# A change to a kernel

A Trainium2 kernel in Tile. Each change is traced through the code before it is run; then its result is given, and at the end why.

## The inputs

From the reference program:

~~~python
D_MODEL = 2048
BATCH = 1
SEQ = 256
DEPTH = 2
PLE_DIM = 256
D_FF = 4 * D_MODEL
EPS = 1e-6
NEG = -1e30
FORCE_BONUS = 1e6
LRU_WIDTH = D_MODEL // 2
LRU_HEADS = 16
LRU_HEAD_DIM = LRU_WIDTH // LRU_HEADS
CONV_WIDTH = 4
LRU_C = 8.0
POOL_WIDTH = D_MODEL // 2
POOL_WINDOWS = (2, 4, 8, 16)
POOL_GROUPS = len(POOL_WINDOWS)
POOL_GROUP_DIM = POOL_WIDTH // POOL_GROUPS
AB_IN = 2 * LRU_WIDTH + POOL_WIDTH
AB_MIX = LRU_WIDTH + POOL_WIDTH
N_HEADS = 16
HEAD_DIM = D_MODEL // N_HEADS
N_KV = 4
HPG = N_HEADS // N_KV
KV_WIDTH = N_KV * HEAD_DIM
CMP_LEN = 32
CMP_STRIDE = 16
CMP_HIDDEN = 512
SEL_LEN = 64
SEL_TOPN = 16
WINDOW = 512
N_BRANCH = 3
Q_BLOCK = 32
C_MIX = N_HEADS * HEAD_DIM
C_IN = C_MIX + 6 * KV_WIDTH + N_BRANCH * N_HEADS
N_EVEN = (DEPTH + 1) // 2
N_ODD = DEPTH // 2
kernel_name = 'hybrid_rglru_pool_nsa'
~~~

The reference program's inputs, by name, type and shape:

~~~text
x: float32 [1, 256, 2048]
p: float32 [2, 1, 256, 256]
ln_mix_g: float32 [2, 2048]
ab_w_in: float32 [1, 2048, 3072]
ab_conv_w: float32 [1, 4, 1024]
ab_conv_b: float32 [1, 1024]
ab_w_rgate: float32 [1, 16, 64, 64]
ab_b_rgate: float32 [1, 1024]
ab_w_igate: float32 [1, 16, 64, 64]
ab_b_igate: float32 [1, 1024]
ab_lambda: float32 [1, 1024]
ab_pool_w: float32 [1, 4, 256, 256]
ab_pool_scale: float32 [1, 1024]
ab_w_out: float32 [1, 2048, 2048]
c_w_in: float32 [1, 2048, 5168]
c_cmp_pos_k: float32 [1, 32, 128]
c_cmp_w1_k: float32 [1, 32, 128, 512]
c_cmp_w2_k: float32 [1, 512, 128]
c_cmp_pos_v: float32 [1, 32, 128]
c_cmp_w1_v: float32 [1, 32, 128, 512]
c_cmp_w2_v: float32 [1, 512, 128]
c_w_out: float32 [1, 2048, 2048]
ln_mlp_g: float32 [2, 2048]
mlp_w_up: float32 [2, 2048, 8192]
mlp_w_down: float32 [2, 8192, 2048]
ln_ple_g: float32 [2, 2048]
ple_w_gate: float32 [2, 2048, 2048]
ple_w_proj: float32 [2, 256, 2048]
ln_final_g: float32 [2048]
~~~

## The kernel

This version passes the check below. Parts that the changes do not touch are left out, as marked.

~~~python
from contextlib import ExitStack
import numpy as np
import concourse.bass as bass
import concourse.tile as tile
from concourse import mybir
from concourse._compat import with_exitstack
F32 = mybir.dt.float32
F32R = mybir.dt.float32r
AF = mybir.ActivationFunctionType
OP = mybir.AluOpType
P = 128
T = 256
D = 2048
KD = D // P
FF = 8192
NH = 16
NKV = 4
HD = 128
NC = 15
EPS = 1e-6
MASK = 1.0e33
LOWEST = -3.0e38
GELU_C = 0.7978845608028654
GELU_S = 0.044715 ** 0.5
QSCALE = HD ** -0.5
SLOPES = [2.0 ** (-0.5 * (h + 1)) for h in range(NH)]
WINDOWS = (2, 4, 8, 16)
KCAT = 528
G_MIX, G_MLP, G_PLE = 0, 32, 64
V_CONV, V_CONVB, V_BR, V_BI, V_LAM, V_POOL = 0, 32, 40, 48, 56, 64
def host_consts():
    ident = np.eye(P, dtype=np.float32)
    p = np.arange(P)[:, None]
    dmat = np.full((P, 272 + KCAT), MASK, np.float64)
    def put(at, i, keys):
        d = (i * P + p) - keys[None, :]
        dmat[:, at:at + len(keys)] = np.where(d >= 0, d, MASK)
# ... lines 38 to 47 left out
    t = np.arange(T)
    inv = np.stack([1.0 / np.minimum(t[:16] + 1, w) for w in WINDOWS])
    inv = np.broadcast_to(inv[None], (P, 4, 16))
    rowok = (np.arange(P) >= 31).astype(np.float32)[:, None]
    f = lambda a: np.ascontiguousarray(a, dtype=np.float32)
    return {"ident": ident, "dmat": f(dmat), "invc": f(inv), "rowok": f(rowok)}
def host_layout(i):
    col = lambda v: np.asarray(v).reshape(-1, P).T
    feat = lambda v: np.asarray(v).T.reshape(-1, P, T).transpose(1, 0, 2)
    c = np.ascontiguousarray
    def tiles(w):
        w = np.asarray(w)
        n = min(4, w.shape[0] // P)
        return w.reshape(-1, n, P, w.shape[1] // 512, 512).transpose(3, 0, 2, 1, 4)
    def blocks(w):
        w = np.asarray(w)
        return w.reshape(w.shape[0] // T, 2, P, 2, 2, 512).transpose(3, 0, 2, 1, 4, 5).reshape(
            2, w.shape[0] // T, P, 4, 512)
    put = {
        "x": c(np.asarray(i["x"][0]).reshape(2, P, D).transpose(1, 0, 2)),
        "xT": c(feat(i["x"][0])),
        "pT": c(np.stack([feat(v[0]) for v in i["p"]])),
        "gfin": c(np.asarray(i["ln_final_g"])[None]),
        "gains": c(np.concatenate([col(i[n]) for n in ("ln_mix_g", "ln_mlp_g", "ln_ple_g")], 1)),
# ... lines 72 to 80 left out
    for n in ("mlp_w_down", "ple_w_gate", "ple_w_proj"):
        put[n] = c(np.stack([blocks(w) for w in i[n]]))
    put["mlp_w_up"] = c(np.stack([np.stack([blocks(np.asarray(w)[:, q * D:(q + 1) * D]) for q in range(4)])
                                  for w in i["mlp_w_up"]]))
    for n in ("c_cmp_w1_k", "c_cmp_w1_v"):
# ... lines 86 to 88 left out
    put["ab_pool_w"] = c(np.asarray(i["ab_pool_w"][0]).reshape(4, 2, P, T).transpose(2, 0, 1, 3))
    for n in ("ab_w_rgate", "ab_w_igate"):
        put[n] = c(np.asarray(i[n][0]).reshape(8, 2, 64, 64).transpose(1, 2, 0, 3))
    return put
@with_exitstack
def trunk(ctx: ExitStack, tc: tile.TileContext, a: dict, out: bass.AP):
    nc = tc.nc
    pool = lambda name, bufs, **kw: ctx.enter_context(tc.tile_pool(name=name, bufs=bufs, **kw))
    cp = pool("cp", 1)
    bigp = pool("bigp", 6)
    rawp = pool("rawp", 3)
    hip = pool("hip", 4)
    lop = pool("lop", 4)
    sm = pool("sm", 2)
    psp = pool("psp", 8, space=bass.MemoryType.PSUM)
    ctx.enter_context(tc.manual_schedule())
    act, dve, pe = nc.scalar, nc.vector, nc.tensor
    def bank():
        return psp.tile([P, 512], F32, name="ps")
    def big(dt=F32R, shape=(P, 8, 512)):
        return bigp.tile(list(shape), dt, name="big")
    def utile():
        return sm.tile([P, 4, T], F32, name="u", bufs=1)
    def ttile():
        return sm.tile([P, T], F32, name="t", bufs=12)
    def bc(x, n):
        return x[:, None, :].to_broadcast([P, n, x.shape[-1]])
    gains = cp.tile([P, 96], F32, name="gains")
    h = cp.tile([P, 2, D], F32, name="h")
    ssq = cp.tile([P, 2, 4], F32, name="ssq")
    rs = cp.tile([P, 4, 2], F32, name="rs")
    jk = cp.tile([P, 512], F32, name="jk")
    vecs = cp.tile([P, 72], F32, name="vecs")
    posT = cp.tile([P, 64], F32, name="posT")
    rowok = cp.tile([P, 1], F32, name="rowok")
    ident = cp.tile([P, P], F32, name="ident")
    ones = cp.tile([P, P], F32, name="ones")
    epsb = cp.tile([P, 1], F32, name="epsb")
    acc = cp.tile([P, T], F32, name="acc")
    nc.gpsimd.memset(ones, 1.0)
    nc.gpsimd.memset(epsb, EPS)
    warm = cp.tile([P, 1], F32, name="warm")
    act.activation(warm, epsb, AF.Exp)
    nc.sync.dma_start(gains, a["gains"])
    xT = big(F32, (P, KD, T))
    def load_x(k0, k1):
        nc.sync.dma_start(xT[:, k0:k1, :], a["xT"][:, k0:k1, :])
# ... lines 136 to 139 left out
    LOOK, AHEAD, SUMS = 3, 3, 4
    def emit_dma(u):
        ld = loads[u]
        ld["raw"] = rawp.tile([P, 4, 512], F32, name="raw")
        nk, w = ld["nk"], ld["w"]
        if u >= 4:
            nc.sync.dma_start(ld["raw"][:, :nk, :w], ld["src"])
            return
        for k, n in ((0, 1), (1, 1), (2, 2)) if u == 0 else ((0, 2), (2, 2)):
            load_x(4 * u + k, 4 * u + k + n)
            nc.sync.dma_start(ld["raw"][:, k:k + n, :w], ld["src"][:, k:k + n, :])
    def dmas(upto):
        while state["dma"] < len(loads) and state["dma"] <= upto:
            emit_dma(state["dma"])
            state["dma"] += 1
    def emit_sum(s):
        if "add" in halves[s]:
            u = halves[s]["at"][0]
            dmas(u)
            halves[s]["src"] = halves[s]["add"](loads[u]["raw"])
    def emit_hi(s):
        u, k0, nk = halves[s]["at"]
        dmas(u + AHEAD - 1)
        w = loads[u]["w"]
        if "add" not in halves[s]:
            at = k0 if isinstance(k0, slice) else slice(k0, k0 + nk)
            halves[s]["src"] = loads[u]["raw"][:, at, :w]
        halves[s]["hi"] = hip.tile([P, 2, 512], F32R, name="hi")
        for k in (slice(0, 1), slice(1, nk)) if s == 0 else (slice(0, nk),):
            act.activation(halves[s]["hi"][:, k, :w], halves[s]["src"][:, k, :], AF.Copy)
    def emit_lo(s):
        lo = halves[s]["lo"] = lop.tile([P, 2, 512], F32R, name="lo")
        src = halves[s]["src"]
        nk, w = src.shape[1], src.shape[2]
        for k in (slice(0, 1), slice(1, nk)) if s == 0 else (slice(0, nk),):
            dve.tensor_tensor(lo[:, k, :w], src[:, k, :], halves[s]["hi"][:, k, :w].bitcast(F32), op=OP.subtract)
    def splits(which, upto):
        while state[which] < len(halves) and state[which] <= upto:
            {"sum": emit_sum, "hi": emit_hi, "lo": emit_lo}[which](state[which])
            state[which] += 1
    def add_load(src, fns):
        nk, w = src.shape[1], src.shape[2]
        u = len(loads)
        loads.append({"src": src, "nk": nk, "w": w})
        for n, fn in enumerate(fns):
            halves.append({"at": (u, 2 * n, min(2, nk - 2 * n))})
            steps.append(("w", len(halves) - 1, fn))
    def add_blocks(src, parts):
        u = len(loads)
        loads.append({"src": src, "nk": 4, "w": 512})
        for k0, nk, add, fn in parts:
            halves.append({"at": (u, k0, nk)} if add is None else {"at": (u, k0, nk), "add": add})
            steps.append(("w", len(halves) - 1, fn))
    def add_hook(fn):
        steps.append(("h", None, fn))
    def after(n, fn):
        later.setdefault(state["step"] + n, []).append(fn)
    def stages(n, fns, at=0, every=1.0):
        for j in range(n):
            for i, f in enumerate(fns):
                after(at + int(j * every) + i, lambda f=f, j=j: f(j))
    def run():
# ... lines 202 to 222 left out
    def linear(w, c0, groups, X, done, order=None, packed=()):
        nk = w.shape[3]
        K = w.shape[1] * nk
        order = order or range(K)
        j0 = 0
        for G in groups:
            box = {}
            def half(hi, lo, j0=j0, G=G, n0=0, box=box):
# ... lines 231 to 233 left out
                for kk in range(2):
                    x = X(order[n0 + kk])
                    first, last = n0 + kk == 0, n0 + kk == K - 1
                    for j in range(G):
                        cols = slice(j * P, (j + 1) * P)
                        if j0 in packed:
                            b = box["b"][j // 2][:, (j % 2) * T:(j % 2 + 1) * T]
                            mm = ((hi, 0), (hi, T), (lo, 0))
                            for n, (wt, x0) in enumerate(mm):
                                pe.matmul(b, lhsT=wt[:, kk, cols], rhs=x[:, x0:x0 + T], start=first and n == 0 and j % 2 == 0,
                                          stop=last and n == 2, skip_group_check=True)
# ... lines 245 to 258 left out
    class Sums:
        def __init__(self, banks):
            self.banks, self.packed, self.t = banks, banks.packed, {}
        def copy(self, j):
            if not self.packed:
                self.t[j] = ttile()
                act.activation(self.t[j], self.banks[j][:, T:], AF.Copy)
        def psum(self, j):
            return self.banks[j // 2][:, (j % 2) * T:(j % 2 + 1) * T]
        def add(self, j, dst=None):
            if self.packed:
                self.t[j] = ttile()
            dst = self.t[j] if dst is None else dst
            if self.packed:
                dve.tensor_copy(dst, self.psum(j))
            else:
                dve.tensor_tensor(dst, self.banks[j][:, :T], self.t[j], op=OP.add)
        def times(self, j, r, dst=None):
            if self.packed:
                self.t[j] = ttile()
                src = self.psum(j)
            else:
                self.add(j)
                src = self.t[j]
            dve.tensor_tensor(self.t[j] if dst is None else dst, src, r, op=OP.mult)
    def square(k):
        t = acc if k == 0 else ttile()
        act.activation(t, xT[:, k, :], AF.Square)
        return t
    def sum_up(k, t):
        if k:
            dve.tensor_tensor(acc, acc, t, op=OP.add)
    def rstd_first(st, key, at):
        std = ttile()
        def first():
            b = bank()
            pe.matmul(b[:, :T], lhsT=ones, rhs=acc, start=True, stop=True)
            act.activation(std, b[:, :T], AF.Sqrt, scale=1.0 / D, bias=epsb)
        def second():
            st[key] = sm.tile([P, T], F32, name="rstd", bufs=2)
            dve.reciprocal(st[key], std)
        after(at, first)
        after(at + 1, second)
    MS, R2, RSTD, HALF = (rs[:, i, :] for i in range(4))
    def mean_square():
        dve.tensor_reduce(MS, ssq, axis=mybir.AxisListType.X, op=OP.add)
    def r2_of():
        mean_square()
        dve.tensor_scalar(R2, MS, 1.0 / D, EPS, op0=OP.mult, op1=OP.add)
        dve.reciprocal(R2, R2)
    def rstd_of():
        mean_square()
        act.activation(RSTD, MS, AF.Sqrt, scale=1.0 / D, bias=epsb)
        dve.reciprocal(RSTD, RSTD)
        dve.tensor_scalar(HALF, RSTD, 0.5, None, op0=OP.mult)
    def spread(st, key):
        dg = ttile().rearrange("p (t n) -> p t n", n=P)
        for t in range(2):
            dve.tensor_scalar(dg[:, t], ident, RSTD[:, t:t + 1], None, op0=OP.mult)
        b = bank()
        pe.matmul(b[:, :T], lhsT=ones, rhs=dg.rearrange("p t n -> p (t n)"), start=True, stop=True)
        st[key] = sm.tile([P, T], F32, name="rstd", bufs=2)
        act.activation(st[key], b[:, :T], AF.Copy)
    def new_x(n=16):
        ts = []
        def X(k):
            while len(ts) <= k // 8:
                ts.append(big())
            return ts[k // 8][:, k % 8, :]
        X.tiles = ts
        return X
    def split_hi(dst, src, **kw):
        act.activation(dst[:, :T], src, AF.Copy, **kw)
    def split_lo(dst, src):
        dve.tensor_tensor(dst[:, T:], src, dst[:, :T].bitcast(F32), op=OP.subtract)
    W = lambda name, l=0: a[name][l]
    X0 = new_x()
    Y = new_x()
    ab = {}
    l0 = ExitStack()
    lp = l0.enter_context(tc.tile_pool(name="lp", bufs=1))
    invc = lp.tile([P, 4, 16], F32, name="invc")
    bdr = lp.tile([P, 2, 8, P], F32, name="bdr")
    nc.gpsimd.memset(bdr, 0.0)
    def load0():
        after(3, lambda: nc.scalar.dma_start(vecs, a["vecs"]))
        for i, n in enumerate(("ab_w_rgate", "ab_w_igate")):
            for s in range(2):
                after(5 + 2 * i + s, lambda i=i, s=s, n=n: nc.scalar.dma_start(
                    bdr[s * 64:(s + 1) * 64, i, :, s * 64:(s + 1) * 64], a[n][s]))
        after(10, lambda: nc.scalar.dma_start(invc, a["invc"]))
        after(11, lambda: load_pw(0))
        after(20, lambda: nc.scalar.dma_start(h, a["x"]))
        for n, (to, of) in enumerate(((posT, "posT"), (rowok, "rowok"), (ident, "ident"))):
            after(24 + 2 * n, lambda to=to, of=of: nc.scalar.dma_start(to, a[of]))
    def load_pw(q):
        ab["pw"] = lp.tile([P, 2, 2, T], F32, name="pw")
        for i in range(2):
            nc.scalar.dma_start(ab["pw"][:, i], a["ab_pool_w"][:, 2 * q + i])
    def start_x():
        squares = {}
        def early(k):
            gk = gains[:, k:k + 1]
            split_hi(X0(k), xT[:, k, :], scale=gk)
            dve.scalar_tensor_tensor(X0(k)[:, T:], xT[:, k, :], gk, X0(k)[:, :T].bitcast(F32),
                                     op0=OP.mult, op1=OP.subtract)
        def sq(k):
            squares[k] = square(k)
# ... lines 367 to 375 left out
    def lru_consts():
        gp = nc.gpsimd
        lam = vecs[:, V_LAM:V_LAM + 8]
        v = cp.tile([P, 8, 8], F32, name="lrus")
# ... lines 380 to 394 left out
        c = ab["c"] = cp.tile([P, 3, 8], F32, name="lruc")
        for i, f in enumerate((-8.0, -16.0, 8.0)):
            gp.tensor_scalar(c[:, i, :], sp, f, None, op0=OP.mult)
    def lru_done(g):
        def done(j0, banks):
            if g == 0:
                rstd_first(ab, "rstd", at=2)
                s1, s2 = big(F32, (P, 16, T)), big(F32, (P, 16, T))
                ab["hl"], ab["pool"] = s1[:, :8, :], [s1[:, 8 + 4 * i:12 + 4 * i, :] for i in range(2)]
                ab["tmp"] = [s2[:, 4 * i:4 * i + 4, :] for i in range(4)]
            xc_, a_, m_, t_ = ab["tmp"]
# ... lines 406 to 411 left out
            def put(j):
                ts.times(j, ab["rstd"], xr(j))
            def last_tap(j):
                act.activation(xc(j), xr(j), AF.Identity, scale=vec(V_CONV + 24, j), bias=vec(V_CONVB, j))
            def conv(j):
                for s in range(1, 4):
                    dve.scalar_tensor_tensor(xc(j)[:, s:], xr(j)[:, :T - s], vec(V_CONV + 8 * (3 - s), j),
                                             xc(j)[:, s:], op0=OP.mult, op1=OP.add)
                b = box[j] = bank()
                for i in range(2):
                    pe.matmul(b[:, i * T:(i + 1) * T], lhsT=bdr[:, i, 4 * g + j, :], rhs=xc(j), start=True,
                              stop=True, skip_group_check=True)
            def gates(j):
                b = box.pop(j)
                act.activation(a_[:, j, :], b[:, :T], AF.Sigmoid, bias=vec(V_BR, j))
                act.activation(t_[:, j, :], b[:, T:], AF.Sigmoid, bias=vec(V_BI, j))
            def gated(j):
                dve.tensor_tensor(xc(j), t_[:, j, :], xc(j), op=OP.mult)
            def decay(j):
                r = a_[:, j, :]
                act.activation(m_[:, j, :], r, AF.Tanh, scale=col(2, j))
                act.activation(t_[:, j, :], r, AF.Exp, scale=col(1, j))
                act.activation(r, r, AF.Exp, scale=col(0, j))
            def grown(j):
                dve.scalar_tensor_tensor(m_[:, j, :], t_[:, j, :], 1.0, m_[:, j, :], op0=OP.add, op1=OP.mult)
            def root():
                act.activation(m_, m_, AF.Sqrt)
            def scan(j):
                dve.tensor_tensor(m_[:, j, :], m_[:, j, :], xc(j), op=OP.mult)
                dve.tensor_tensor_scan(xr(j), a_[:, j, :], m_[:, j, :], 0.0, op0=OP.mult, op1=OP.add)
# ... lines 442 to 446 left out
    def pool_done(q):
        def done(j0, banks):
            ts = Sums(banks)
            bufs = ab["pool"]
            box = {"src": None}
            def scale(j):
                if j == 0:
                    box["u"] = box["src"] = utile()
                ts.times(j, ab["rstd"], box["u"][:, j, :])
            def level(lev):
                t0 = 2 if lev == 2 * q + 2 else 0
                sh = 1 << (lev - 1)
                src, dst = box["src"], bufs[lev % 2]
                dve.tensor_tensor(dst[:, t0:, sh:], src[:, t0:, sh:], src[:, t0:, :T - sh], op=OP.add)
                dve.tensor_copy(dst[:, t0:, :sh], src[:, t0:, :sh])
                box["src"] = dst
            def mean(half):
                win = 2 * q + half
                s = bufs[(win + 1) % 2][:, 2 * half:2 * half + 2, :]
                z = box["u"][:, 2 * half:2 * half + 2, :]
                e = ttile()[:, :32].rearrange("p (t n) -> p t n", n=16)
                dve.tensor_tensor(e, s[:, :, :16], bc(invc[:, win, :], 2), op=OP.mult)
                dve.tensor_tensor(e, e, z[:, :, :16], op=OP.subtract)
                dve.scalar_tensor_tensor(z, s, 1.0 / WINDOWS[win], z, op0=OP.mult, op1=OP.subtract)
                dve.tensor_copy(z[:, :, :16], e)
            def mix(half):
                b = box["b%d" % half] = bank()
                z = box["u"]
                for jc in range(2):
                    for it in range(2):
                        pe.matmul(b[:, jc * T:(jc + 1) * T], lhsT=ab["pw"][:, half, it, jc * P:(jc + 1) * P],
                                  rhs=z[:, 2 * half + it, :], start=(it == 0), stop=(it == 1),
                                  skip_group_check=True)
                if half == 1 and q == 0:
                    load_pw(1)
            def mixed_hi(half):
                for jc in range(2):
                    k = 2 * (2 * q + half) + jc
                    split_hi(Y(8 + k), box["b%d" % half][:, jc * T:(jc + 1) * T], scale=vecs[:, V_POOL + k:V_POOL + k + 1])
            def mixed(half):
                for jc in range(2):
                    k = 2 * (2 * q + half) + jc
                    dve.scalar_tensor_tensor(Y(8 + k)[:, T:], box["b%d" % half][:, jc * T:(jc + 1) * T],
                                             vecs[:, V_POOL + k:V_POOL + k + 1], Y(8 + k)[:, :T].bitcast(F32),
                                             op0=OP.mult, op1=OP.subtract)
# ... lines 492 to 497 left out
    def gelu_square(x, tmp):
        act.activation(tmp, x, AF.Square, scale=GELU_S)
    def gelu_inner(x, tmp):
        dve.scalar_tensor_tensor(tmp, tmp, 1.0, x, op0=OP.add, op1=OP.mult)
# ... lines 502 to 506 left out
            def put(j):
                ts.times(j, ab["rstd"])
                t1[j] = ttile()
            def product(j):
                dve.scalar_tensor_tensor(t1[j], t1[j], 1.0, ts.t[j], op0=OP.add, op1=OP.mult)
                dve.scalar_tensor_tensor(t1[j], t1[j], 0.5, ab["hl"][:, 4 * q + j, :], op0=OP.mult, op1=OP.mult)
            def split(j):
                split_hi(y(j), t1[j])
                split_lo(y(j), t1[j])
# ... lines 516 to 523 left out
    PLAIN, OWNR = (("Q2", "P3"), ("P4", "C4")), ("Q1", "Q5", "P7", "P6")
    ph = {}
    ph["close"] = lambda: ph["mp"].close()
    def begin():
        ph["B"], ph["sets"] = [], 0
    def tools():
        mp = ph["mp"] = ExitStack()
        pool_ = mp.enter_context(tc.tile_pool(name="mp", bufs=1))
# ... lines 532 to 535 left out
        S = big()
        one = pool_.tile([P, 2, 4, T], F32R, name="s1")
# ... lines 538 to 541 left out
        ph["pT"] = pool_.tile([P, 2, 512], F32R, name="pT")
    def slot():
        ph["nT"] += 1
        return ph["T"][ph["nT"] % 3]
    def wtiles():
        return utile().rearrange("p a b -> p (a b)").rearrange("p (n c) -> p n c", c=512), ph["w2"]
# ... lines 548 to 556 left out
        def acc_of(r):
            while len(B) <= roles[r]:
                B.append(bank())
            return B[roles[r]]
        def product(r, x, hi, lo, n, end):
            b = acc_of(r)
            x_hi, x_lo = x
            pe.matmul(b, lhsT=x_hi, rhs=hi[:, n, :], start=r not in begun, stop=False, skip_group_check=True)
            pe.matmul(b, lhsT=x_lo, rhs=hi[:, n, :], start=False, stop=False, skip_group_check=True)
            pe.matmul(b, lhsT=x_hi, rhs=lo[:, n, :], start=False, stop=end, skip_group_check=True)
            begun.add(r)
        def A(p, k, t):
            x = X(2 * p + k)
            return x[:, t * P:(t + 1) * P], x[:, T + t * P:T + (t + 1) * P]
        def plain(p, k):
            def fn(hi, lo):
                for n in range(2):
                    for t in range(2):
                        product(PLAIN[t][n], A(p, k, t), hi, lo, n, k == 1 and p == order[-1])
                if k == 1 and p == order[-1]:
                    post(w.get("w"), [[acc_of(PLAIN[t][n]) for n in range(2)] for t in range(2)])
            return fn
        def own_fns(p):
            def sx(x):
                v = ph["S"][S][p][:, x - 1, :]
                return v[:, :P], v[:, P:]
            def first(raw):
                t = w["t"] = slot()
                dve.tensor_tensor(t, raw[:, 0::3, :], raw[:, 1:2, :].to_broadcast([P, 2, 512]), op=OP.add)
                return t
            def second(raw):
                t = slot()
                dve.tensor_tensor(t[:, 0], w["t"][:, 0], raw[:, 3], op=OP.add)
                dve.tensor_tensor(t[:, 1], t[:, 0], raw[:, 2], op=OP.add)
                return t
            def fn(*what):
                def f(hi, lo):
                    for n, (r, x) in enumerate(what):
                        product(r, x() if callable(x) else sx(x), hi, lo, n, False if r in PLAIN[0] + PLAIN[1] else p == last[r])
                    if p == owned[-1] and what[0][0] == "P6":
                        for d, g in enumerate((out1, out2, out3)):
                            after(d, g)
                return f
# ... lines 600 to 603 left out
        def out1():
            w1, w2 = w["w"] = wtiles()
            for to, r in ((w1[:, 0], "Q1"), (w2[:, 0], "P7"), (w2[:, 1], "Q5")):
                act.activation(to, acc_of(r), AF.Copy)
            dve.tensor_tensor(w1[:, 1], acc_of("P6"), w1[:, 0], op=OP.subtract)
        def out2():
            w1, w2 = w["w"]
            dve.scalar_tensor_tensor(w2[:, 0], w2[:, 0], -1.0, w1[:, 1], op0=OP.mult, op1=OP.subtract)
            dve.tensor_tensor(w1[:, 1], w1[:, 1], w2[:, 1], op=OP.subtract)
        def out3():
            w1, w2 = w["w"]
            dve.scalar_tensor_tensor(w2[:, 1], w2[:, 0], -1.0, w2[:, 1], op0=OP.mult, op1=OP.subtract)
        def column(p, n):
            def fn(hi, lo):
                for k in range(2):
                    for t in range(2):
                        product(PLAIN[t][n], A(p, k, t), hi, lo, k, k == 1 and p == order[-1])
                if p == order[-1]:
                    splits("lo", state["step"] + 2)
                    by_n(n, [acc_of(PLAIN[t][n]) for t in range(2)])
            return fn
# ... lines 625 to 640 left out
    def scratch(banks, i):
        return banks[i % 2][i // 2].rearrange("p (j t) -> p j t", t=T)
    def turn(banks, i, of):
        b = scratch(banks, i)
        for j in range(2):
            for t in range(2):
                pe.transpose(b[:, j, t * P:(t + 1) * P], of(t, i // 2, (2 * i + j) % 4), ident)
    def s_sums(n, a11, a12, a21, a22):
        f = slot().rearrange("p a b -> p (a b)")[:, :n * 512].rearrange("p (i s c) -> p i s c", s=4, c=P)
        for o, x, y, op in ((0, a22, a21, OP.subtract), (1, f[:, :, 0], a11, OP.add),
                            (2, a21, a11, OP.subtract), (3, a12, f[:, :, 1], OP.subtract)):
            dve.tensor_tensor(f[:, :, o], x, y, op=op)
        return f
    TWO, THREE = ((2, 3), (0, 1, 4, 5, 2, 6, 3, 7)), ((1, 2, 3), (0, 4, 1, 5, 2, 6, 3, 7))
# ... lines 655 to 657 left out
            def wide(t):
                ht = h[:, t, n2 * 1024:(n2 + 1) * 1024].rearrange("p (n c) -> p n c", c=512)
                if r is None:
                    dve.tensor_tensor(ht, ht, w[t], op=OP.add)
                else:
                    dve.scalar_tensor_tensor(ht, w[t], r[:, t:t + 1], ht, op0=OP.mult, op1=OP.add)
            def adds(n):
                for t in range(2):
                    if r is None:
                        dve.tensor_tensor(hb(t, n), hb(t, n), banks[t][n], op=OP.add)
                    else:
                        dve.scalar_tensor_tensor(hb(t, n), banks[t][n], r[:, t:t + 1], hb(t, n), op0=OP.mult, op1=OP.add)
# ... lines 670 to 683 left out
    def x_after(n2, banks, X, gi, sx=None, at=0):
        hb = lambda t, n: h[:, t, n2 * 1024 + n * 512:n2 * 1024 + (n + 1) * 512]
        gain = lambda k: gains[:, gi + k:gi + k + 1]
        def squares(n):
            for t in range(2):
                act.activation(jk, hb(t, n), AF.Square, accum_out=ssq[:, t, 2 * n2 + n:2 * n2 + n + 1])
        def back(n):
            for i in (2 * n, 2 * n + 1):
                turn(banks, i, lambda t, n, c: hb(t, n)[:, c * P:(c + 1) * P])
        def high(i):
            for j in range(2):
                k = 8 * n2 + 2 * i + j
                split_hi(X(k), scratch(banks, i)[:, j], scale=gain(k))
        def low(i):
            for j in range(2):
                k = 8 * n2 + 2 * i + j
                dve.scalar_tensor_tensor(X(k)[:, T:], scratch(banks, i)[:, j], gain(k), X(k)[:, :T].bitcast(F32),
                                         op0=OP.mult, op1=OP.subtract)
        def keep(which):
            fx = box["fx"] = box.get("fx") or wtiles()
            for x, i in enumerate(which):
                for j in range(2):
                    act.activation(fx[len(which) - 1][:, x, j * T:(j + 1) * T], scratch(banks, i)[:, j], AF.Copy,
                                   scale=gain(2 * i + j))
        def sums(which):
            fx = box["fx"][len(which) - 1][:, :len(which)].rearrange("p i (j t) -> p i j t", t=T)
            f = s_sums(len(which), *(fx[:, :, j, t * P:(t + 1) * P] for t in range(2) for j in range(2)))
            S = ph["S"][sx][which]
            act.activation(S[:, :, :, :P], f, AF.Copy)
            after(1, lambda: dve.tensor_tensor(S[:, :, :, P:], f, S[:, :, :, :P].bitcast(F32), op=OP.subtract))
# ... lines 714 to 725 left out
    def out_sets(w, order, Y, X, gi, mid):
        for n2 in range(2):
            if n2:
                add_hook(mid)
                add_hook(tools)
            mm_set(lambda p, n2=n2: w[n2][p], order, Y, h_out(n2, None, X, gi, 0))
    def ple_load(l):
        pst = utile()[:, :2, :]
        nc.scalar.dma_start(pst, a["pT"][l])
        def split():
            for k in range(2):
                split_hi(ph["pT"][:, k, :], pst[:, k, :])
                split_lo(ph["pT"][:, k, :], pst[:, k, :])
        after(4, split)
    def mlp(l, X, Xn):
        H = new_x()
        def up_out(q, n2):
            def post(w, banks):
                W = w or wtiles()
                def adds(n):
                    for t in range(2):
                        if w:
                            dve.tensor_tensor(W[t][:, n], banks[t][n], W[t][:, n], op=OP.add)
                def relu(n):
                    for t in range(2):
                        act.activation(W[t][:, n], W[t][:, n] if w else banks[t][n], AF.Relu)
                    for t in range(2):
                        act.activation(W[t][:, n], W[t][:, n], AF.Square)
                def back(n):
                    for i in (2 * n, 2 * n + 1):
                        turn(banks, i, lambda t, n, c: W[t][:, n, c * P:(c + 1) * P])
                def high(i):
                    k = 2 * i
                    act.activation(Hs[n2][:, k:k + 2, :T], scratch(banks, i), AF.Copy)
                def low(i):
                    k = 2 * i
                    dve.tensor_tensor(Hs[n2][:, k:k + 2, T:], scratch(banks, i), Hs[n2][:, k:k + 2, :T].bitcast(F32),
                                      op=OP.subtract)
                def sums(which):
                    v = [W[t][:, len(which) - 1].rearrange("p (i j c) -> p i j c", j=2, c=P)[:, 2 - len(which):] for t in range(2)]
                    f = s_sums(len(which), v[0][:, :, 0], v[0][:, :, 1], v[1][:, :, 0], v[1][:, :, 1])
                    for x, i in enumerate(which):
                        after(1, lambda x=x, i=i: s_back(i, f[:, x]))
                        after(2, lambda i=i: s_split(i))
                def s_back(i, f):
                    b = scratch(banks, i).rearrange("p j (s n) -> p (j s) n", n=P)
                    for o in range(4):
                        pe.transpose(b[:, o], f[:, o], ident)
                def s_split(i):
                    b = scratch(banks, i).rearrange("p j (s n) -> p (j s) n", n=P)
                    S = ph["S"][1][i]
                    act.activation(S[:, :, :P], b, AF.Copy)
                    dve.tensor_tensor(S[:, :, P:], b, S[:, :, :P].bitcast(F32), op=OP.subtract)
                for n in range(2):
                    after(n, lambda n=n: (adds(n), relu(n)))
# ... lines 781 to 789 left out
        def start():
            H(15)
            Hs.extend(H.tiles)
            ple_load(l)
# ... lines 794 to 805 left out
    def ple(l, X, Xn):
        st = {}
        def proj(n2):
            def post(w, banks):
                e = st["e"]
                for t in range(2):
                    for n in range(2):
                        act.activation(e[:, t, n2 * 1024 + n * 512:n2 * 1024 + (n + 1) * 512], banks[t][n], AF.Copy, scale=0.5)
            n_set = ph["sets"]
            mm_set(lambda p: a["ple_w_proj"][l][n2][p], [0], lambda k: ph["pT"][:, k, :], post)
            ph["sets"] = n_set
        def gate(n2):
# ... lines 818 to 821 left out
            def last(n, banks):
                W = st.setdefault("W", None) or wtiles()
# ... lines 824 to 827 left out
                def add(t):
                    dve.scalar_tensor_tensor(W[t][:, n], W[t][:, n], 1.0, eb(t, n), op0=OP.add, op1=OP.mult)
                    dve.tensor_tensor(hb(t, n), hb(t, n), W[t][:, n], op=OP.add)
                    last_square(t, n2, n)
                def times_gain(t):
                    dve.tensor_tensor(hg(t, n), hb(t, n), gb(n), op=OP.mult)
# ... lines 834 to 844 left out
            def post(w, banks):
# ... lines 846 to 849 left out
                W = wtiles()
                def tanh(n):
                    for t in range(2):
                        act.activation(W[t][:, n], banks[t][n], AF.Tanh, scale=HALF[:, t:t + 1])
                def add(n):
                    for t in range(2):
                        dve.scalar_tensor_tensor(W[t][:, n], W[t][:, n], 1.0, eb(t, n), op0=OP.add, op1=OP.mult)
                        dve.tensor_tensor(hb(t, n), hb(t, n), W[t][:, n], op=OP.add)
# ... lines 858 to 864 left out
        def load_e():
            st["e"] = big(F32, (P, 2, D))
            if l == 1:
                st["g"] = big(F32, (P, 2, D))[:, 0]
                st["hg"] = big(F32, (P, 2, D))
                g = a["gfin"]
                nc.scalar.dma_start(st["g"], g.to_broadcast([P, D]))
        def last_square(t, n2, n):
            act.activation(jk, h[:, t, n2 * 1024 + n * 512:n2 * 1024 + (n + 1) * 512], AF.Square,
                           accum_out=ssq[:, t, 2 * n2 + n:2 * n2 + n + 1])
        def finish():
# ... lines 876 to 880 left out
            for t in range(2):
                r = RSTD[:, t:t + 1]
                dve.scalar_tensor_tensor(o[:, t, c], h[:, t, c], r, st["g"][:, c], op0=OP.mult, op1=OP.mult)
                b = slice(768 * t, 768 * t + 768)
                act.activation(o[:, 0, b], o[:, 0, b], AF.Copy, scale=RSTD[:, 0:1])
                nc.sync.dma_start(out[:, 0, b], o[:, 0, b])
            nc.sync.dma_start(out[:, :, c], o[:, :, c])
            for t in range(2):
                b = slice(768 * t, 768 * t + 768)
                dve.tensor_scalar(o[:, 1, b], o[:, 1, b], RSTD[:, 1:2], None, op0=OP.mult)
                nc.sync.dma_start(out[:, 1, b], o[:, 1, b])
        add_hook(load_e)
        for n2 in range(2):
            post, last = gate(n2)
            mm_set(lambda p, n2=n2: a["ple_w_gate"][l][n2][p], range(8), X, post, between={4: lambda n2=n2: proj(n2)},
                   hooks={5: rstd_of} if n2 == 0 else {}, by_n=last if l == 1 and n2 == 1 else None)
        add_hook(ph["close"])
    X1 = new_x()
    begin()
    out_sets(a["ab_w_out"], [*range(4, 8), *range(4)], Y, X1, G_MLP, mid=l0.close)
    X2 = new_x()
    mlp(0, X1, X2)
    X3 = new_x()
    ple(0, X2, X3)
    l1 = ExitStack()
    at = {}
    def open1():
        kp = l1.enter_context(tc.tile_pool(name="kp", bufs=1))
        at["kp"] = kp
        at["kcat"] = kp.tile([P, NKV, KCAT], F32, name="kcat")
        vv = big(F32, (P, 4096))
        at["vs"], at["vw"] = (vv[:, i * 1024:(i + 1) * 1024].rearrange("p (g i d) -> p g i d", i=2, d=P)
                              for i in range(2))
        at["w2"] = [vv[:, 2048 + i * 512:2560 + i * 512].rearrange("p (c d) -> p c d", d=P) for i in range(2)]
        at["gcols"] = vv[:, 3072:3840].rearrange("p (k c) -> p k c", c=48)
        at["vc"] = kp.tile([P, NKV, P], F32, name="vc")
        at["dm"] = kp.tile([P, 272 + KCAT], F32, name="dm")
        at["gates"] = kp.tile([P, 2, 3 * NH], F32, name="gates")
        nc.gpsimd.memset(at["kcat"][:, :, 271:272], 0.0)
        nc.gpsimd.memset(at["vc"][0:16], 0.0)
        nc.scalar.dma_start(at["dm"], a["dmat"])
        for i, n in enumerate(("c_cmp_w2_k", "c_cmp_w2_v")):
            nc.scalar.dma_start(at["w2"][i], a[n])
        nc.scalar.dma_start(at["gcols"], a["c_w_gates"])
    def blocks_done(which):
        def done(j0, banks):
            if which == 0:
                after(0, lambda: spread(at, "rstd"))
                at["blkt"] = big(F32, (P, 4, 32, NC))
            blk = at["blk%d" % which] = big(F32R, (P, 32, P))
            nc.gpsimd.memset(blk[:, :, 60:64].bitcast(F32), 0.0)
            nc.gpsimd.memset(blk[:, :, 124:128].bitcast(F32), 0.0)
            ts = Sums(banks)
            tmp = {}
            def put(g):
                ts.times(g, at["rstd"])
                z = ts.t[g]
                src = bass.AP(tensor=z.tensor, offset=z[:, 0:1].offset, ap=[list(z.ap[0]), [1, 32], [16, NC]])
                pos = posT[:, 32 * which:32 * which + 32, None].to_broadcast([P, 32, NC])
                tmp[g] = at["blkt"][:, g]
                dve.tensor_tensor(tmp[g], src, pos, op=OP.add)
            def high(g):
                act.activation(blk[:, :, g * NC:(g + 1) * NC], tmp[g], AF.Copy)
            def low(g):
                dve.tensor_tensor(blk[:, :, 64 + g * NC:64 + (g + 1) * NC], tmp[g],
                                  blk[:, :, g * NC:(g + 1) * NC].bitcast(F32), op=OP.subtract)
            stages(4, [ts.copy, put, high, low], at=1)
        return done
    def compress_steps(which):
        w1 = a["c_cmp_w1_k" if which == 0 else "c_cmp_w1_v"]
        box = {}
        def half(hi, lo, l0_):
# ... lines 953 to 955 left out
            for ll in range(2):
                l_ = l0_ + ll
                for n, w in enumerate((hi, lo)):
                    pe.matmul(box["b"], lhsT=blk[:, l_, :], rhs=w[:, ll, :], start=(l_ == 0 and n == 0),
                              stop=(l_ == 31 and n == 1), skip_group_check=True)
            if l0_ == 30:
                s = utile()[:, :2, :].rearrange("p a b -> p (a b)")
                act.activation(s, box["b"], AF.Copy)
                after(1, lambda: compress_out(which, s))
        for l4 in range(0, 32, 4):
            yield w1[l4 // 4], [lambda hi, lo, q=l4 + 2 * n: half(hi, lo, q) for n in range(2)]
    def compress_out(which, s):
        b = bank()
        bv = b.rearrange("p (c r) -> p c r", r=P)
        for c in range(4):
            pe.transpose(bv[:, c, :], s[:, c * P:(c + 1) * P], ident)
        x, t1 = (ttile().rearrange("p (c r) -> p c r", r=64) for _ in range(2))
        act.activation(t1, bv[:, :, 64:], AF.Copy)
        def one():
            dve.tensor_tensor(x, bv[:, :, :64], t1, op=OP.add)
            gelu_square(x, t1)
        def two():
            gelu_inner(x, t1)
            act.activation(t1, t1, AF.Tanh, scale=GELU_C)
        def three():
            dve.scalar_tensor_tensor(x, t1, 1.0, x, op0=OP.add, op1=OP.mult)
# ... lines 982 to 985 left out
    def compress_kv(which, x):
        w2 = at["w2"][which]
        b = bank()
        if which == 0:
            for c in range(4):
                pe.matmul(b[:, :64], lhsT=w2[:, c, :], rhs=x[:, c, :], start=(c == 0), stop=(c == 3))
            act.activation(at["kcat"][:, :, 256:271], b[:, :60].rearrange("p (g n) -> p g n", n=NC),
                           AF.Copy, scale=0.5)
        else:
            for g in range(NKV):
                for c in range(4):
                    pe.matmul(b[:NC, g * P:(g + 1) * P], lhsT=x[:, c, g * NC:(g + 1) * NC], rhs=w2[:, c, :],
                              start=(c == 0), stop=(c == 3), skip_group_check=True)
            act.activation(at["vc"][:NC], b[:NC, :].rearrange("p (g d) -> p g d", d=P), AF.Copy, scale=0.5)
    def keys_done(which):
        def done(j0, banks):
            ts = Sums(banks)
            kcat = at["kcat"]
            def put(g):
                if which == 0:
                    ts.times(g, at["rstd"], kcat[:, g, 272:528])
                else:
                    ts.add(g)
                    for i, to in ((1, 0), (0, 128)):
                        r = slice(i * P, (i + 1) * P)
                        dve.tensor_tensor(kcat[:, g, to:to + P], ts.t[g][:, r], at["rstd"][:, r], op=OP.mult)
            stages(4, [ts.copy, put], at=1)
        return done
    def values_done(name):
        def done(j0, banks):
            ts = Sums(banks)
            def put(g):
                ts.times(g, at["rstd"])
            def tr(g):
                b = box[g] = bank()
                for i in range(2):
                    pe.transpose(b[:, i * P:(i + 1) * P], ts.t[g][:, i * P:(i + 1) * P], ident)
            def back(g):
                act.activation(at[name][:, g], box.pop(g)[:, :T].rearrange("p (i d) -> p i d", d=P), AF.Copy)
            box = {}
            stages(4, [ts.copy, put, tr, back], at=1)
        return done
    def gate_cols():
        raw = at["gcols"]
        w = at["gw"] = big(F32R, (P, KD, P))
        for c in (3 * NH, 64 + 3 * NH):
            nc.gpsimd.memset(w[:, :, c:c + 16].bitcast(F32), 0.0)
        act.activation(w[:, :, :48], raw, AF.Copy)
        dve.tensor_tensor(w[:, :, 64:112], raw, w[:, :, :48].bitcast(F32), op=OP.subtract)
    def gate_mm():
        b = bank()
        for k in range(KD):
            pe.matmul(b, lhsT=at["gw"][:, k, :], rhs=X3(k), start=(k == 0), stop=(k == KD - 1))
        t = ttile()
        g = ttile()
        act.activation(t, b[:, T:], AF.Copy)
        def one():
            dve.tensor_tensor(g, b[:, :T], t, op=OP.add)
            dve.tensor_tensor(g, g, at["rstd"], op=OP.mult)
        after(0, one)
        after(1, lambda: gate_tr(g))
    def gate_tr(g):
        gates = at["gates"]
        b = bank()
        for i in range(2):
            pe.transpose(b[:, i * P:(i + 1) * P], g[:, i * P:(i + 1) * P], ident)
        bv = b[:, :T].rearrange("p (i c) -> p i c", c=P)
        act.activation(gates, bv[:, :, 64:112], AF.Copy)
        dve.tensor_tensor(gates, bv[:, :, :48], gates, op=OP.add)
        act.activation(gates, gates, AF.Tanh, scale=0.5)
        dve.tensor_scalar(gates, gates, 0.5, 0.5, op0=OP.mult, op1=OP.add)
        dve.tensor_scalar(gates[:, 0, :NH], gates[:, 0, :NH], rowok, None, op0=OP.mult)
    O = new_x()
    def queries_done(h0, banks):
        if h0 == 0:
            aw = big(F32, (P, 4096))
            at["q"] = aw[:, :1024].rearrange("p (j t) -> p j t", t=T)
            at["s"] = [[aw[:, 1024 + 800 * n:1296 + 800 * n], aw[:, 1296 + 800 * n:1824 + 800 * n]] for n in range(2)]
            at["pt"] = aw[:, 2624:3392].rearrange("p (b c) -> p b c", b=2)
            at["pc"] = aw[:, 3392:3648]
        n = 2 * len(banks)
        for j in range(n):
            hh = h0 + j
            st = {}
            def put(hh=hh, j=j):
                dve.scalar_tensor_tensor(at["q"][:, hh % 4, :], banks[j // 2][:, (j % 2) * T:(j % 2 + 1) * T],
                                         QSCALE / SLOPES[hh], at["rstd"], op0=OP.mult, op1=OP.mult)
            after(0, put)
            every = 1 if h0 + n == NH else 8 // n
            first = (0 if every == 1 else 1) + every * j
            for d, f in enumerate((att_scores, att_max, att_exp, att_scale, att_values, att_out)):
                after(first + d, lambda f=f, hh=hh, st=st: f(hh, st))
            after(first + (5 if every == 1 else 6), lambda hh=hh, st=st: split_lo(O(hh), st["o"][:, :T]))
    SEG = ((0, 128, 144, 272), (0, 256, 272, 528))
    BRANCH = (2, 0, 1)
    def att_scores(hh, st):
        kcat = at["kcat"][:, hh // 4, :]
        q = at["q"][:, hh % 4, :]
        st["p"] = at["s"][hh % 2]
        b0, b1 = bank(), bank()
        pe.matmul(b0[:, :272], lhsT=q[:, :P], rhs=kcat[:, 128:400], start=True, stop=True, skip_group_check=True)
        pe.matmul(b0[:, 272:288], lhsT=q[:, P:], rhs=kcat[:, 256:272], start=True, stop=True, skip_group_check=True)
        pe.matmul(b1[:, :256], lhsT=q[:, P:], rhs=kcat[:, 0:256], start=True, stop=True, skip_group_check=True)
        pe.matmul(b1[:, 256:], lhsT=q[:, P:], rhs=kcat[:, 272:528], start=True, stop=True, skip_group_check=True)
        st["b"] = ((b0[:, 0:128], b0[:, 128:144], b0[:, 144:272]), (b1[:, :256], b0[:, 272:288], b1[:, 256:]))
    def att_max(hh, st):
        dm = at["dm"]
        mz = st["mz"] = sm.tile([P, 3, 2, 3], F32, name="mz", bufs=4)
        for i in range(2):
            for x in range(3):
                seg = slice(SEG[i][x], SEG[i][x + 1])
                off = slice(272 * i + SEG[i][x], 272 * i + SEG[i][x + 1])
                c = BRANCH[x]
                dve.tensor_tensor_reduce(st["p"][i][:, seg], st["b"][i][x], dm[:, off], SLOPES[hh], LOWEST,
                                         OP.subtract, OP.max, mz[:, 0, i, c:c + 1])
        dve.tensor_scalar(mz[:, 0], mz[:, 0], -1.0, None, op0=OP.mult)
    def att_exp(hh, st):
        mz = st["mz"]
        for i in range(2):
            for x in range(3):
                s = st["p"][i][:, SEG[i][x]:SEG[i][x + 1]]
                c = BRANCH[x]
                act.activation(s, s, AF.Exp, bias=mz[:, 0, i, c:c + 1], accum_out=mz[:, 1, i, c:c + 1])
    def att_scale(hh, st):
        mz = st["mz"]
        dve.reciprocal(mz[:, 2], mz[:, 1])
        dve.tensor_tensor(mz[:, 2], mz[:, 2], at["gates"][:, :, hh::NH], op=OP.mult)
        for i in range(2):
            for x in range(3):
                s = st["p"][i][:, SEG[i][x]:SEG[i][x + 1]]
                f = mz[:, 2, i, BRANCH[x]:BRANCH[x] + 1]
                dve.tensor_scalar(s, s, f, None, op0=OP.mult)
        s0, s1 = st["p"]
        b0, b1 = st["b"] = bank(), bank()
        tr = pe.transpose
        tr(b0[:, 0:128], s0[:, 144:272], ident)
        tr(b0[:, 128:256], s1[:, 272:400], ident)
        tr(b0[:, 256:384], s1[:, 400:528], ident)
        tr(b0[:16, 384:512], s0[:, 128:144], ident)
        tr(b1[:, 0:128], s0[:, 0:128], ident)
        tr(b1[:, 128:256], s1[:, 128:256], ident)
        tr(b1[:, 256:384], s1[:, 0:128], ident)
        tr(b1[:16, 384:512], s1[:, 256:272], ident)
    def att_values(hh, st):
        g = hh // 4
        b0, b1 = st["b"]
        pt, pc = at["pt"], at["pc"]
        act.activation(pt[:, 0, :], b0[:, :384], AF.Copy)
        act.activation(pc[:16, :P], b0[:16, 384:512], AF.Copy)
        dve.tensor_copy(pt[:, 1, :], b1[:, :384])
        dve.tensor_copy(pc[:16, P:], b1[:16, 384:512])
        b = st["o"] = bank()
        ops = [(at["vs"][:, g, 0, :], pt[:, 0, 0:256], 0), (at["vw"][:, g, 0, :], pt[:, 1, 0:256], 0),
               (at["vc"][:16, g, :], pc[:16, :], 0),
               (at["vs"][:, g, 1, :], pt[:, 0, 256:384], P), (at["vw"][:, g, 1, :], pt[:, 1, 256:384], P)]
        for n, (v, x, c0) in enumerate(ops):
            pe.matmul(b[:, c0:T], lhsT=v, rhs=x, start=(n == 0), stop=(n == len(ops) - 1),
                      skip_group_check=True)
    def att_out(hh, st):
        split_hi(O(hh), st["o"][:, :T])
    wc = a["c_w_in"]
    add_hook(open1)
    linear(wc, 2048, [4], X3, blocks_done(0), packed=[0])
    linear(wc, 2560, [4], X3, blocks_done(1))
    cs = [compress_steps(0), compress_steps(1)]
    def interleaved(c0, done, comp):
        s0, l0_, h0 = len(steps), len(loads), len(halves)
        linear(wc, c0, [4], X3, done)
        own = []
        for u in range(l0_, len(loads)):
            own.append((loads[u], [fn for kind, s, fn in steps[s0:] if halves[s]["at"][0] == u]))
        del steps[s0:], loads[l0_:], halves[h0:]
        for ld, fns in own:
            add_load(ld["src"], fns)
            got = next(comp, None)
            if got is not None:
                add_load(*got)
    interleaved(3072, keys_done(0), cs[0])
    interleaved(4096, keys_done(1), cs[0])
    interleaved(3584, values_done("vs"), cs[1])
    add_hook(gate_cols)
    interleaved(4608, values_done("vw"), cs[1])
    add_hook(gate_mm)
    linear(wc, 0, [4, 4, 4, 2, 2], X3, queries_done, packed=range(16))
    X4 = new_x()
    begin()
    out_sets(a["c_w_out"], range(8), O, X4, G_MLP + 16, mid=l1.close)
    X5 = new_x()
    mlp(1, X4, X5)
    ple(1, X5, None)
    run()
def kernel(**inputs):
# ... lines 1178 to 1182 left out
    for n, v in given.items():
        arrays[f"in_{n}"] = v
        aps[n] = nc.dram_tensor(f"in_{n}", v.shape, mybir.dt.from_np(v.dtype), kind="ExternalInput").ap()
    out = nc.dram_tensor("out_0", (P, 2, D), F32, kind="ExternalOutput").ap()
# ... lines 1187 to 1192 left out
~~~

## The check

Each version is built for the chip and then run in the instruction-level simulator with its race detector on. The run must end, and the outputs must be finite and agree with the reference within bounds. A version can fail by a data race, a semaphore race, a deadlock, NaN or inf, wrong values, a read of memory that it has not written, or a refusal by the build. The simulator fills memory that was never written with NaN and refuses most reads of bytes that still belong to an earlier tile. Tile gives a tile its slot at its first write; tiles of one tag take their slots in the order in which the code first writes them, while other ready work may be reordered; a deadlock over slots is found when the kernel is built.

## Change 1, to the kernel above

~~~diff
--- before.py
+++ after.py
@@ -107,10 +107,11 @@
         return psp.tile([P, 512], F32, name="ps")
     def big(dt=F32R, shape=(P, 8, 512)):
         return bigp.tile(list(shape), dt, name="big")
+    small = {}
     def utile():
         return sm.tile([P, 4, T], F32, name="u", bufs=1)
     def ttile():
-        return sm.tile([P, T], F32, name="t", bufs=12)
+        return small["tp"].tile([P, T], F32, name="t", bufs=12)
     def bc(x, n):
         return x[:, None, :].to_broadcast([P, n, x.shape[-1]])
     gains = cp.tile([P, 96], F32, name="gains")
@@ -337,6 +338,7 @@
     ab = {}
     l0 = ExitStack()
     lp = l0.enter_context(tc.tile_pool(name="lp", bufs=1))
+    small["tp"] = l0.enter_context(tc.tile_pool(name="tp0", bufs=1))
     invc = lp.tile([P, 4, 16], F32, name="invc")
     bdr = lp.tile([P, 2, 8, P], F32, name="bdr")
     nc.gpsimd.memset(bdr, 0.0)
@@ -906,6 +908,8 @@
     at = {}
     def open1():
         kp = l1.enter_context(tc.tile_pool(name="kp", bufs=1))
+        small["stack"] = ExitStack()
+        small["tp"] = small["stack"].enter_context(tc.tile_pool(name="tp1", bufs=1))
         at["kp"] = kp
         at["kcat"] = kp.tile([P, NKV, KCAT], F32, name="kcat")
         vv = big(F32, (P, 4096))
@@ -1058,11 +1062,15 @@
     O = new_x()
     def queries_done(h0, banks):
         if h0 == 0:
-            aw = big(F32, (P, 4096))
-            at["q"] = aw[:, :1024].rearrange("p (j t) -> p j t", t=T)
-            at["s"] = [[aw[:, 1024 + 800 * n:1296 + 800 * n], aw[:, 1296 + 800 * n:1824 + 800 * n]] for n in range(2)]
-            at["pt"] = aw[:, 2624:3392].rearrange("p (b c) -> p b c", b=2)
-            at["pc"] = aw[:, 3392:3648]
+            small["stack"].close()
+            ap = l1.enter_context(tc.tile_pool(name="ap", bufs=1))
+            at["q"] = ap.tile([P, 4, T], F32, name="q")
+            at["s"] = [[ap.tile([P, n], F32, name="s%d%d" % (i, n)) for n in (272, 528)] for i in range(2)]
+            at["near"] = [ap.tile([P, T], F32, name=n) for n in ("near", "cmp")]
+            pt = big(F32R, (P, 4096))
+            at["pt"] = pt[:, :1024]
+            at["v"] = pt[:, 1024:3072].rearrange("p (s b g d) -> p s b g d", s=2, b=2, g=NKV)
+            split_values()
         n = 2 * len(banks)
         for j in range(n):
             hh = h0 + j
@@ -1078,6 +1086,11 @@
             after(first + (5 if every == 1 else 6), lambda hh=hh, st=st: split_lo(O(hh), st["o"][:, :T]))
     SEG = ((0, 128, 144, 272), (0, 256, 272, 528))
     BRANCH = (2, 0, 1)
+    def split_values():
+        v = at["v"]
+        for b, x in enumerate((at["vs"], at["vw"])):
+            after(b, lambda b=b, x=x: act.activation(v[:, 0, b], x[:, :, 0, :], AF.Copy))
+            after(b + 1, lambda b=b, x=x: dve.tensor_tensor(v[:, 1, b], x[:, :, 0, :], v[:, 0, b].bitcast(F32), op=OP.subtract))
     def att_scores(hh, st):
         kcat = at["kcat"][:, hh // 4, :]
         q = at["q"][:, hh % 4, :]
@@ -1120,24 +1133,26 @@
         tr = pe.transpose
         tr(b0[:, 0:128], s0[:, 144:272], ident)
         tr(b0[:, 128:256], s1[:, 272:400], ident)
-        tr(b0[:, 256:384], s1[:, 400:528], ident)
-        tr(b0[:16, 384:512], s0[:, 128:144], ident)
-        tr(b1[:, 0:128], s0[:, 0:128], ident)
-        tr(b1[:, 128:256], s1[:, 128:256], ident)
-        tr(b1[:, 256:384], s1[:, 0:128], ident)
+        tr(b0[:, 256:384], s0[:, 0:128], ident)
+        tr(b0[:, 384:512], s1[:, 128:256], ident)
+        tr(b1[:, 0:128], s1[:, 400:528], ident)
+        tr(b1[:, 128:256], s1[:, 0:128], ident)
+        tr(b1[:16, 256:384], s0[:, 128:144], ident)
         tr(b1[:16, 384:512], s1[:, 256:272], ident)
     def att_values(hh, st):
         g = hh // 4
         b0, b1 = st["b"]
-        pt, pc = at["pt"], at["pc"]
-        act.activation(pt[:, 0, :], b0[:, :384], AF.Copy)
-        act.activation(pc[:16, :P], b0[:16, 384:512], AF.Copy)
-        dve.tensor_copy(pt[:, 1, :], b1[:, :384])
-        dve.tensor_copy(pc[:16, P:], b1[:16, 384:512])
         b = st["o"] = bank()
-        ops = [(at["vs"][:, g, 0, :], pt[:, 0, 0:256], 0), (at["vw"][:, g, 0, :], pt[:, 1, 0:256], 0),
-               (at["vc"][:16, g, :], pc[:16, :], 0),
-               (at["vs"][:, g, 1, :], pt[:, 0, 256:384], P), (at["vw"][:, g, 1, :], pt[:, 1, 256:384], P)]
+        far, (near, cmp) = at["pt"], at["near"]
+        act.activation(far[:, :512], b0, AF.Copy)
+        act.activation(near, b1[:, :T], AF.Copy)
+        dve.tensor_copy(cmp[:16, :], b1[:16, T:])
+        dve.tensor_tensor(far[:, 512:], b0, far[:, :512].bitcast(F32), op=OP.subtract)
+        ops = [(at["vc"][:16, g, :], cmp[:16, :], 0)]
+        ops += [(at[n][:, g, 1, :], near[:, i * P:(i + 1) * P], P) for i, n in enumerate(("vs", "vw"))]
+        for i in range(2):
+            x = far.rearrange("p (s b c) -> p s b c", s=2, b=2)[:, :, i]
+            ops += [(at["v"][:, 0, i, g], x[:, 0], 0), (at["v"][:, 1, i, g], x[:, 0], 0), (at["v"][:, 0, i, g], x[:, 1], 0)]
         for n, (v, x, c0) in enumerate(ops):
             pe.matmul(b[:, c0:T], lhsT=v, rhs=x, start=(n == 0), stop=(n == len(ops) - 1),
                       skip_group_check=True)
~~~

### Trace

1. Hunks in order.
 - `small = {}`; `ttile()` takes tag "t" (12 x 1 KiB) from `small["tp"]` instead of `sm`.
 - `tp0` opens on `l0` after `lp`.
 - `open1` opens `tp1` on its own stack, above `kp`.
 - `queries_done(0)` closes `tp1` and opens `ap` on `l1` with tiles q, s0272, s0528, s1272, s1528, near and cmp. A `big(F32R)` named `pt` replaces `aw`, and `split_values()` is queued.
 - `split_values` writes hi and lo of block 0 of `vs` and `vw`.
 - `att_scale` lays the transposes out differently in b0 and b1.
 - `att_values` has new copies and nine matmuls instead of five.

2. Who sets `small["tp"]` before each use? `tp0` is set in the body, before `run()`. The printed `ttile` callers of layer 0 (`square`, `rstd_first`, `Sums`, `mean`, the gelu `put`) run before `mid=l0.close`. That hook sits after the whole n2=0 set of `out_sets`, which itself needs Y. After it, printed `mlp`, `ple` and `x_after` use `wtiles`, `utile` and `jk`, not `ttile`. The next callers are `spread`, `Sums`, `compress_out` and `gate_mm`, all after `add_hook(open1)`. Parts of `x_after`, `mlp`, `ple`, `h_out` and `mm_set` are left out; nothing printed there calls it.

3. Does a `ttile` get used after `small["stack"].close()`? Let `values_done("vw")` fire at step s. Its stages start at 1, so `put(3)` is at s+5, `tr(3)` at s+6 and `back(3)` at s+7. Two compress halves follow (s+1, s+2), then the `gate_mm` hook, then K=16 in pairs: eight halves to about s+10, where `queries_done(0)` is called. `compress_out` starts near s+3, and its `one`, `two`, `three` and `compress_kv` follow at short delays, partly unprinted. `gate_tr` comes one step after `gate_mm`. The query `put` writes `at["q"]`, which is no longer a `ttile`. The margin is a few steps, and the printed uses precede the close.

4. Pool order: `kp`, then `tp1`, then `tp1` closed, then `ap`, all last-in first-out. `l1.close` pops `ap` and then `kp`, at the hook after the n2=0 set of `c_w_out`, past all heads. On layer 0, `tp0` pops before `lp`, and `tools` opens `mp` after that. Reusing the bytes of `tp1` for `ap` is the same kind of reuse as `lp` giving way to `mp`; Tile orders accesses through tile releases.

5. Space, per partition.
 - `cp`: 384+16384+32+32+2048+288+256+32+512+512+32+1024+32, plus lrus 256 and lruc 96, is 21920 with 32-byte padding.
 - `bigp` 98304, `rawp` 24576, `hip` and `lop` 32768, `sm` 4096+2048+384=6528. The base is 184096.
 - `kp`: 8448+2048+3200+384=14080.
 - `ap`: 4096+2x(1088+2112)+2048=12544.
 - The sum is 210720, against about 208 KiB usable (the Trainium skill's SBUF page gives about that after the descriptor scratch). The old peak by the same count was 210464, so growth is 256 bytes and about 2100 remain.
 - `lp`: 256+8192+4096, plus `tp0` 12288, is 24832 above the base, which also fits; unprinted tiles were there before. The `mp` phase is 12 KiB lighter.

6. Does the new `big` block on a slot? Live at this point are X3 (2), `vv`, O (2) and `pt`: six of six, with `pt` in the place `aw` had. `blkt`, `blk0`, `blk1` and `gw` have had their last readers before. `pt` is first written at delay 0 by `split_values`, before O's first write in `att_out`. No cycle appears.

7. `split_values` shapes: `pt[:, 1024:3072]` is 2048 elements = 2x2x4x128. `v[:, 0, b]` is [P,4,128], and `x[:, :, 0, :]` from `(g i d)` is [P,4,128]. The ACT copies run at delays 0 and 1, the DVE subtractions at 1 and 2. For head 0, `first`=1 and `att_values` is at 1+4=5. So both halves are written before the first read. `vs` and `vw` were filled by `back`, by s+7.

8. Are the transposes in the right order? `keys_done(1)` puts window block 1 at kcat 0:128 and block 0 at 128:256; compressed keys are at 256:272 and selected keys at 272:528. For t=0, s0[0:128] is window block 0, 128:144 compressed, 144:272 selected block 0. For t=1, s1[0:128] is window block 1, 128:256 window block 0, 272:400 and 400:528 selected blocks 0 and 1. The new b0 is therefore sel0 t0, sel0 t1, win0 t0, win0 t1. The new b1 is sel1 t1, win1 t1, cmp t0 and cmp t1, the last two on 16 rows.

9. Evacuation: `far[:, :512]` is hi of b0, `far[:, 512:]` its remainder. `"p (s b c)"` gives c=256, with b=0 selected and b=1 window, matching `at["v"]` order (vs, vw). `near` columns 0:128 go with `vs` block 1 and 128:256 with `vw` block 1, both into output columns 128:256. `cmp[:16]` reads b1[:16, 256:512], which both 16-row transposes wrote. No unwritten PSUM is read.

10. Matmuls: op 0 (`vc`, K=16) has `start=True` over columns 0:256, so the following eight add. The `near` ops write 128 columns from 128 onwards. The three F32R terms hi·hi, lo·hi, hi·lo cover block 0 for both branches. Stationary and moving dtypes agree in each op: F32 with F32, F32R with F32R. The F32R bytes are written through F32R views by ACT and DVE. Nothing is dropped except lo·lo, as elsewhere in the kernel. The short `vc` tile shares row group 0 with the full-array tiles, so it is not a different row tile beside them.

11. Is b1 read by two engines at once? `act.activation(near, b1[:, :T])` and `dve.tensor_copy(cmp[:16, :], b1[:16, T:])` share bank and quadrant 0, with no data link. The Trainium skill's PSUM page says even read against read collides. Tile's bank tracker serialises any same-bank pair of two engines within a tensor, reads included, so the pair is ordered. On b0, the DVE subtraction waits for hi anyway. ACT order far, near and DVE order cmp, lo make no cycle.

12. Overwrites by the next head: `near`, `cmp` and `far` have one buffer each; tracked write-after-read dependencies hold them until the matmuls finish. `at["s"]` alternates on `hh % 2` as before. `at["pc"]` has no remaining reader. `bank()` moved earlier takes no slot until its first matmul.

13. Weighing. No certain fault was met. The riskiest accesses are the ACT and DVE reads of b1, closed by Tile's same-bank serialisation, and the `tp1` close, closed by the eight query halves before `queries_done(0)`. Space fits by about 2100 bytes. The forecast is a pass, with residual doubt over unprinted `ttile` uses.

Verdict before the run: it passes the check (chance of passing: 82 in 100).

### Result

The version passed the check.

## Why change 1 passed

A near version deadlocked:

~~~text
DeadlockException: Deadlock detected!
Tile big_11667 (needed by I-11668, InstActivation from kernel.py::332) is waiting for a slot of tag 'big' (without tag= or offset=, a tile's tag is its name) of pool 'bigp' (bufs=6); all of that tag's slots are held by big_10567, big_10568, big_10831, big_8308, big_8643, big_8697.
Tile raw_11787 (needed by I-11788, InstDMACopy from kernel.py::147) is waiting for a slot of tag 'raw' (without tag= or offset=, a tile's tag is its name) of pool 'rawp' (bufs=3); all of that tag's slots are held by raw_11520, raw_11608, raw_11697.
If the tiles on a line above must be live at the same time, raise bufs= for their tag or give some of them another tag.
[cut]
~~~

From that version to this one:

~~~diff
--- before.py
+++ after.py
@@ -112,5 +112,5 @@
         return sm.tile([P, 4, T], F32, name="u", bufs=1)
     def ttile():
-        return sm.tile([P, T], F32, name="t", bufs=12)
+        return small["tp"].tile([P, T], F32, name="t", bufs=12)
     def bc(x, n):
         return x[:, None, :].to_broadcast([P, n, x.shape[-1]])
@@ -339,4 +339,5 @@
     l0 = ExitStack()
     lp = l0.enter_context(tc.tile_pool(name="lp", bufs=1))
+    small["tp"] = l0.enter_context(tc.tile_pool(name="tp0", bufs=1))
     invc = lp.tile([P, 4, 16], F32, name="invc")
     bdr = lp.tile([P, 2, 8, P], F32, name="bdr")
@@ -908,4 +909,6 @@
     def open1():
         kp = l1.enter_context(tc.tile_pool(name="kp", bufs=1))
+        small["stack"] = ExitStack()
+        small["tp"] = small["stack"].enter_context(tc.tile_pool(name="tp1", bufs=1))
         at["kp"] = kp
         at["kcat"] = kp.tile([P, NKV, KCAT], F32, name="kcat")
@@ -1060,10 +1063,11 @@
     def queries_done(h0, banks):
         if h0 == 0:
-            aw = big(F32, (P, 4096))
-            at["q"] = aw[:, :1024].rearrange("p (j t) -> p j t", t=T)
-            at["s"] = [[aw[:, 1024 + 800 * n:1296 + 800 * n], aw[:, 1296 + 800 * n:1824 + 800 * n]] for n in range(2)]
+            small["stack"].close()
+            ap = l1.enter_context(tc.tile_pool(name="ap", bufs=1))
+            at["q"] = ap.tile([P, 4, T], F32, name="q")
+            at["s"] = [[ap.tile([P, n], F32, name="s%d%d" % (i, n)) for n in (272, 528)] for i in range(2)]
+            at["near"] = [ap.tile([P, T], F32, name=n) for n in ("near", "cmp")]
             pt = big(F32R, (P, 4096))
             at["pt"] = pt[:, :1024]
-            at["near"] = aw[:, 2624:2880], aw[:, 2880:3136]
             at["v"] = pt[:, 1024:3072].rearrange("p (s b g d) -> p s b g d", s=2, b=2, g=NKV)
             split_values()
~~~

The count of `big` tiles is where it could most easily have broken. From `queries_done(0)` through the heads, X3 holds two (every query `linear` reads it), `vv` one (`vs`, `vw`), O two, `pt` one: six, with `bufs=6`. The line that keeps it so is `at["q"] = ap.tile([P, 4, T], F32, name="q")` with its neighbours: queries, scores, `near` and `cmp` moved out of `big`.

The near version kept `aw = big(F32, (P, 4096))` beside `pt`, making seven. Its message has `big_11667` needed by an InstActivation, with six holders. Likely that is `split_hi` in `att_out` starting O's second tile; the holders are likely X3, `vv`, `aw` and `pt` (adjacent ids 10567, 10568) and O's first tile. The held `raw` slots are then likely a consequence: later query weights cannot advance and X3 cannot be released.

The `ttile` moves pay for `ap`: with the 12288 bytes of "t" still in `sm`, the sum would be 184096+12288+14080+12544 = 223008, above the about 208 KiB usable (not run). Closing `tp1` first gives 210720.

The deciding rule is from the message and the code: a tag's live tiles may not exceed `bufs`.

On a chip. No chip run of this version is shown, and a pass in the simulator leaves that open.

The trace in hindsight. Step 6 decided it: "six of six, with `pt` in the place `aw` had" is the exact count, and the near version shows what a seventh does. Step 5's sums recount correctly: 184096, 14080, 12544, 210720. One detail is false: step 3 calls `at["q"]` "no longer a `ttile`", but before the change it was a view of `aw`, a `big` tile; nothing rests on it. The run settles the doubts of steps 3 and 5, closing `tp1` and fitting `ap`, for the build and simulator. Steps 2 and 3 leaned on left-out lines (in `compress_out`, with its call of `compress_kv`, and in `run` and `x_after`) for the last `ttile` use. Step 13 names b1 and the `tp1` close as riskiest, although the slot count of step 6 was the tightest margin.

To carry over. When a change adds a long-lived tile to a tag, count the live tiles of that tag up to the last lazily created one (here O's second tile), and check that any tile moved elsewhere fits the pools open at that moment.
